# A change to a kernel

A Trainium2 kernel in raw Bass. Each change is traced through the code before it is run; then its result is given, and at the end why.

## The inputs

From the reference program:

~~~python
D_MODEL = 1024
BATCH = 1
SEQ = 512
DEPTH = 1
D_MIX = D_MODEL
D_HGRN = D_MIX // 2
HGRN_HEAD_DIM = 128
HGRN_HEADS = D_HGRN // HGRN_HEAD_DIM
HGRN_CHUNK = 64
D_ATTN = D_MIX - D_HGRN
ATTN_HEAD_DIM = 64
ATTN_HEADS = D_ATTN // ATTN_HEAD_DIM
DILATED_PATTERNS = ((128, 1), (512, 4), (2048, 16))
D_IN_PROJ = 4 * D_HGRN + 3 * D_ATTN
N_EXPERTS = 32
TOP_K = 4
D_EXPERT = D_MODEL
SWIGLU_ALPHA = 1.702
SWIGLU_LIMIT = 7.0
MOE_BLOCK = 128
NORM_EPS = 1e-6
kernel_name = 'hymba_hgrn2_dilated_moe_block'
_drawn_inputs = setup_inputs
def setup_inputs(seed: int = 0) -> dict:
    key = jax.random.key(seed)
    ks = jax.random.split(key, 16)
    f32 = jnp.float32
    nrm = lambda k, shape, scale: jax.random.normal(k, shape, f32) * scale
    return {
        'x': jax.random.normal(ks[0], (BATCH, SEQ, D_MODEL), f32),
        'norm1_g': 1.0 + nrm(ks[1], (DEPTH, D_MODEL), 0.02),
        'w_in': nrm(ks[2], (DEPTH, D_MODEL, D_IN_PROJ), D_MODEL ** -0.5),
        'hgrn_lb_logits': nrm(ks[3], (DEPTH + 1, D_HGRN), 0.5),
        'hgrn_norm_g': 1.0 + nrm(ks[4], (DEPTH, D_HGRN), 0.02),
        'attn_norm_g': 1.0 + nrm(ks[5], (DEPTH, D_ATTN), 0.02),
        'w_out': nrm(ks[6], (DEPTH, D_MIX, D_MODEL), D_MIX ** -0.5),
        'norm2_g': 1.0 + nrm(ks[7], (DEPTH, D_MODEL), 0.02),
        'router_w': nrm(ks[8], (DEPTH, D_MODEL, N_EXPERTS), D_MODEL ** -0.5),
        'router_b': nrm(ks[9], (DEPTH, N_EXPERTS), 0.01),
        'w_up': nrm(ks[10], (DEPTH, N_EXPERTS, D_MODEL, 2 * D_EXPERT), D_MODEL ** -0.5),
        'b_up': nrm(ks[11], (DEPTH, N_EXPERTS, 2 * D_EXPERT), 0.01),
        'w_down': nrm(ks[12], (DEPTH, N_EXPERTS, D_EXPERT, D_MODEL), D_EXPERT ** -0.5),
        'b_down': nrm(ks[13], (DEPTH, N_EXPERTS, D_MODEL), 0.01),
        'final_norm_g': 1.0 + nrm(ks[14], (D_MODEL,), 0.02),
    }
def setup_inputs(seed=0):
    import zlib
    import numpy as np
    out = dict(_drawn_inputs(seed))
    spreads = {}
    factors = {'hgrn_norm_g': 3.163, 'b_up': 8.0, 'b_down': 8.0, 'final_norm_g': 2.872}
    for name, (base, spread) in spreads.items():
        noise = np.random.default_rng([zlib.crc32(name.encode()), seed]).standard_normal(out[name].shape)
        drawn = base * np.exp(spread * noise) if base else spread * noise
        out[name] = __import__('jax').numpy.asarray(drawn.astype(out[name].dtype))
    for name, factor in factors.items():
        out[name] = (out[name] * factor).astype(out[name].dtype)
    return out
~~~

## The kernel

This version passes the check below. Parts that the changes do not touch are left out, as marked.

~~~python
import math
from contextlib import ExitStack
import numpy as np
import concourse.bass as bass
from concourse import mybir
F32 = mybir.dt.float32
F32R = mybir.dt.float32r
I32 = mybir.dt.int32
ALU = mybir.AluOpType
ACT = mybir.ActivationFunctionType
AX = mybir.AxisListType
P = 128
SEQ = 512
TT = SEQ // P
D = 1024
DK = D // P
HALF = D // 2
HH = 4
AH = 8
DH = HALF // AH
CH = 32
NCH = SEQ // CH
# ... lines 23 to 40 left out
def shape_constants():
# ... lines 42 to 48 left out
    blocks = []
    for delta in range(TT - 1, -1, -1):
# ... lines 51 to 54 left out
        blocks.append(np.where(count > 0, np.log(np.maximum(count, 1)) * DH ** 0.5, NEG))
    cols["pairs"] = np.concatenate(blocks, 1)
    cols["chunk_causal"] = ((p // CH == f // CH) & (p <= f)) * 1.0
    cols["chunk_go"] = np.broadcast_to((np.arange(SEQ) % CH != 0)[None, :], (P, SEQ)) * 1.0
# ... lines 59 to 69 left out
def hybrid_moe_block(nc, x, norm1_g, w_in, lb_logits, hgrn_g, attn_g, w_out, norm2_g, router_w,
# ... lines 71 to 78 left out
    with ctx:
        sems = {}
        def S(name):
            if name not in sems:
                sems[name] = ctx.enter_context(nc.semaphore(name))
            return sems[name]
# ... lines 85 to 121 left out
        V = at("v_rows", [P, TT, HALF])
        AQ = at("aq_T", [P, 4, SEQ])
        AK = at("ak_T", [P, 4, SEQ])
# ... lines 125 to 136 left out
        KDT = at("k_end_rows", [P, 2, TT, P])
# ... lines 138 to 154 left out
        osq = over("attn_sq", [P, TT, DH], fk0 + 20480)
        assert fk0 + 20480 + 1024 <= g0
        H2T = HT[:, 0:HH, :].rearrange("p k s -> p (k s)").rearrange("p (b k m) -> p b k m", b=2, m=P)
        H2 = over("h2_rows", [P, TT, D], v0)
        G2 = over("g2_rows", [P, D], v0 + 16384)
        bias_raw = over("bias_raw", [64, NF + D], v0 + 20480)
        LG = over("router_work", [P, 8, TT * NE], oa0)
        assert v0 + 20480 + 12288 <= oa0 and oa0 + 8192 <= hg0
        top[0] = hg0
        end = top[0] + 46 * 1024 + 512
        assert end <= nc.sbuf_usable_end, (end, nc.sbuf_usable_end)
        slot_at = [(hg0 if n < 6 else fk0 - 6 * 8192 if n < 9 else fk0 - RAW * 8192) + n * 8192 for n in range(RAW)]
        raw = [over(f"w_raw{n}", [P, NF], slot_at[n]) for n in range(RAW)]
        wl = [over(f"w_low{n}", [P, NF], slot_at[n], F32R) for n in range(RAW)]
        assert fk0 + 3 * 8192 <= g0
        wh = over("w_high", [P, SPL, NF], g0, F32R)
        assert g0 + SPL * 8192 <= hg0
        top[0] = shared
        XG = at("gathered", [P, D])
        xh = at("x_high", [P, DK, P], F32R)
        xl = at("x_low", [P, DK, P], F32R)
        gl0 = top[0]
        GL = at("glu", [P, D])
        LN = at("lin", [P, D])
        SG = at("sig", [P, D])
        ah = at("a_high", [P, DK, P], F32R)
        al0 = top[0]
        al = at("a_low", [P, DK, P], F32R)
        y0 = top[0]
        Y = at("y_rows", [P, D])
        BSU = at("bias_sel_up", [64, P], F32R)
        BSD = at("bias_sel_down", [64, P], F32R)
        BSU2 = at("bias_sel_up_half", [64, P], F32R)
        BSD2 = at("bias_sel_down_half", [64, P], F32R)
        ID = at("expert_ids", [P, NE + 1], I32)
        ES = at("bias_row_at", [64, NE + 1])
        small_row = at("small_row", [P, NE])
        IDXG = at("gather_rows", [P, 1], I32)
        IDXS = at("scatter_rows", [P, 1], I32)
        assert top[0] <= fk0 - 3 * 8192
        SEL = over("slot_sel", [P, TT, P], y0)
        FU = over("up_fold", [P, NF], gl0 + 4096, F32R)
        FY = over("down_fold", [P, D], y0, F32R)
        FM = over("fold", [P, P], fm0, F32R)
        items = over("item_work", [P, 2, MAXX, NE], gl0 + 4096)
        itw = over("block_work", [P, 1 + 2 * TT, NE], gl0 + 8192)
        itf2 = over("item_small", [P, MAXX], gl0 + 8192 + 1536)
        TA = over("turn_sel", [P, TOPK, TT, P], gl0 + 4096)
        TB = over("turn_vals", [P, TOPK, TT, NE, 2], gl0)
        TW = over("turn_work", [P, TOPK, TT, NE], al0)
        TP = over("turn_pos_work", [P, TOPK, TT, NE], al0 + 2048)
        XF = over("final_rows", [P, TT, D], shared)
        GF = over("final_g_rows", [P, D], shared + 16384)
        YF = over("final_out", [P, TT, D], shared + 16384 + 4096)
        PS = ctx.enter_context(nc.psum_tensor("psum", [P, 8, 512], F32))
        vec_T = small[:, 0:24]
        g1c, lbc, hgc, agc = small[:, 0:8], small[:, 8:16], small[:, 16:20], small[:, 20:24]
        ss1, r1 = small[:, 24:28], small[:, 28:32]
        lbe = small[:, 32:40]
        lbm, lbz, lb, oml = small[:, 40:44], small[:, 44:48], small[:, 48:52], small[:, 52:56]
        mx, nmx = small[:, 56:64], small[:, 64:72]
        den, rden = small[:, 72:80], small[:, 80:88]
        ss2, r2 = small[:, 88:92], small[:, 92:96]
        ssa, ra = small[:, 96:128], small[:, 128:160]
        dec = small[:, 160:192]
        rtmp = small[:, 192:224]
        top8 = small[:, 224:256].rearrange("p (t n) -> p t n", n=8)
        rt = small[:, 256:264].rearrange("p (a t) -> p a t", t=TT)
        itf = small[:, 264:280]
        warm = small[:, 280:283]
        key_col, rank, is_small, place = (small[0:NE, 112 + n:113 + n] for n in range(4))
        key_row, diag, perm = LG[:, 6, 0:NE], LG[:, 6, NE:2 * NE], LG[:, 6, 2 * NE:3 * NE + 1]
        twice = LG[:, 1, 0:2 * NE]
        turn_pos = small[:, 96:112]
        counts = small[:, 288:320]
        jobs = [("vec",)] + [("hT", k) for k in range(DK)]
        for g in ("f", "q", "v"):
            jobs += [(g, j) for j in range(4)]
        BETWEEN = ("g", "aq", "ak", "av")
        for h in range(HH):
            g = BETWEEN[h]
# ... lines 236 to 247 stand in the diff
        for i in range(TT + 2):
            jobs += [("x2", i, n) for n in range(2) if i < TT]
            jobs += [("h2T", i - 1, n) for n in range(2) if 1 <= i <= TT]
            jobs += [("lg", i - 2) for _ in range(1) if i >= 2]
        jobs += [("pos",)]
        number = {name: n for n, name in enumerate(jobs)}
        uses = [len([n for n in range(len(jobs)) if n % 8 == b]) for b in range(8)]
        bank_full = [S(f"bank_full{b}") for b in range(8)]
        bank_free = [S(f"bank_free{b}") for b in range(8)]
        def bank(*name):
            return PS[:, number[name] % 8, :]
        def full(eng, *name):
            n = number[name]
            eng.wait_ge(bank_full[n % 8], n // 8 + 1)
        def freed(eng, *name):
            n = number[name]
            eng.wait_ge(bank_free[n % 8], n // 8 + 1)
        def free_sem(*name):
            return bank_free[number[name] % 8]
        def full_sem(*name):
            return bank_full[number[name] % 8]
        GROUPS = {"f": 1, "g": 3, "q": 0, "v": 2, "aq": 4, "ak": 5, "av": 6}
        GORDER = ["f", "q", "v", "g", "aq", "ak", "av"]
        def used(eng, c):
            g = GORDER[c // 4]
            full(eng, g, 3 if g in ("v", "av") else c % 4)
        KB = {0: 0, 1: 512, 3: 896, 2: 1024}
        EOFF = [128 * i * (i + 1) // 2 for i in range(TT)]
        U = PS[:, 0:4, :]
        Yp = PS[:, 4:6, :]
        T = PS[:, 6:8, :].rearrange("p b (k m) -> p (b k) m", m=P)
        Tflat = PS[:, 6:8, :].rearrange("p b f -> p (b f)")
        Uflat = PS[:, 0:4, :].rearrange("p b (f two) -> p (b f) two", two=2)
        Yflat = PS[:, 4:6, :].rearrange("p b f -> p (b f)")
        raw_landed = [S(f"raw_landed{s}") for s in range(RAW)]
        wh_ready, wl_ready, chunk_used = S("wh_ready"), S("wl_ready"), S("chunk_used")
        t_full, t_free = S("t_full"), S("t_free")
        sel_ready, idxg_ready, idxs_ready = S("sel_ready"), S("idxg_ready"), S("idxs_ready")
        slot_ready, turns_ready = S("slot_ready"), S("turns_ready")
        gathered, acc_added, blocks_added = S("gathered"), S("acc_added"), S("blocks_added")
        xh_ready, ah_ready, bsu_ready, bsd_ready = S("xh_ready"), S("ah_ready"), S("bsu_ready"), S("bsd_ready")
        u_free, lin_ready, lin_clipped, a_ready = S("u_free"), S("lin_ready"), S("lin_clipped"), S("a_ready")
        y_ready, y_full = S("y_ready"), S("y_full")
        u_half, u_folded, y_half = S("u_half"), S("u_folded"), S("y_half")
        order_ready, ids_ready = S("order_ready"), S("ids_ready")
        class Chunks:
            def __init__(self, reg, mul, off):
                self.reg, self.mul, self.off = reg, mul, off
            def count(self, n, extra=0):
                return self.reg * self.mul + (self.off + n + extra)
            def slot(self, n, ring):
                return (self.off + n) % ring
            def turn(self, n, ring):
                return self.reg * (self.mul // ring) + (self.off + n) // ring
            def starts(self, n):
                return self.off + n if self.mul == 0 else NC + n
        CHUNKS = [("up", c) for c in range(UPC)] + [("down", c) for c in range(DNC)]
        FIRST = Chunks(0, 0, 0)
        SECOND = Chunks(0, 0, UPC)
        END = Chunks(0, 0, UPC + NC * (NE - 1))
        THIRD = Chunks(0, 0, UPC + NC)
        LAST = Chunks(0, 0, UPC + NC * (NE - 2))
        def big_chunks(i):
            return Chunks(i, 2 * NC, UPC + 2 * NC)
        def small_chunks(i):
            return Chunks(i, 2 * NC, UPC + 3 * NC)
        def over_chunks(j):
            return Chunks(j, NC, NC * NE)
        SEL0, SEL1, X0, TURNS, X1 = range(5)
        def use_a(e):
            return e * 2 + 5
        def use_x(e):
            return e * 2 + 2
        LAST_A = use_x(NE)
        OVER = LAST_A + 1
        block = ctx.enter_context(nc.Block())
        @block.sync
        def _(sp):
            xv = x.rearrange("(t p) d -> p t d", p=P)
            for i in range(TT):
# ... lines 328 to 350 left out
            sp.dma_start(X[:, :, :], xv).then_inc(S("x_again"), 16)
# ... lines 352 to 370 left out
            sp.wait_ge(S("attn_read"), AH)
# ... lines 372 to 473 left out
        def hgrn_exps(act, h):
# ... lines 475 to 484 left out
            act.activation(dec[:, NCH * b:NCH * (b + 1)], B[:, CH - 1::CH], ACT.Exp).then_inc(S("exps"), 1)
        @block.scalar
        def _(act):
# ... lines 488 to 526 left out
            for j in range(4):
                full(act, "v", j)
                act.activation(V[:, j, :], bank("v", j), ACT.Copy).then_inc(free_sem("v", j), 1)
            for c in range(12, 16):
                w_high(c)
            def projected(h, j):
# ... lines 533 to 536 left out
                else:
                    buf = {"aq": AQ, "ak": AK, "av": AV}[g]
# ... lines 539 to 541 left out
            def end_rows(h):
                full(act, "kdT", h)
                act.activation(KDT[:, h % 2, :, :], bank("kdT", h).rearrange("p (t m) -> p t m", m=P), ACT.Copy
# ... lines 545 to 559 left out
            for h in range(AH):
                for i in range(TT):
                    act.wait_ge(S("neg_max"), TT * h + i + 1)
                    s = E[:, h % 2, EOFF[i]:EOFF[i] + P * (i + 1)]
                    act.activation(s, s, ACT.Exp, bias=nmx[:, TT * (h % 2) + i:TT * (h % 2) + i + 1], scale=DH ** -0.5,
# ... lines 565 to 723 left out
        def _(dve):
# ... lines 725 to 781 left out
            def chunked(ap):
                return ap.rearrange("p (c s) -> p c s", s=CH)
            def decays(h):
# ... lines 785 to 790 left out
                mid = bc[:, :, CH // 2 - 1:CH // 2].broadcast_to([P, NCH, CH])
                end = bc[:, :, CH - 1:CH].broadcast_to([P, NCH, CH])
                dve.tensor_tensor(chunked(DE[:, :]), end, bc, ALU.subtract).then_inc(S("decays"), 1)
                dve.tensor_tensor(chunked(DD[:, :]), bc, mid, ALU.subtract).then_inc(S("decays"), 1)
                dve.wait_ge(S("decays"), 3 * h + 2)
                dve.tensor_scalar(DD[:, :], DD[:, :], 80.0, -80.0, ALU.min, ALU.max).then_inc(S("decays"), 1)
            def scaled(h):
                b = h % 2
                dve.wait_ge(S("exps"), 5 * h + 5)
                if h == 0:
                    freed(dve, "q", 3)
                for buf, by in ((QE, Q), (KE, K), (KD, K), (QB, Q)):
                    dve.tensor_tensor(buf[:, b, :], buf[:, b, :], by[:, h, :], ALU.mult).then_inc(S("qk_scaled"), 1)
            decays(0)
            scaled(0)
            for c in range(12, 16):
                w_low(c)
            for h in range(HH):
                b = h % 2
                full(dve, "sc", h)
                dve.scalar_tensor_tensor(A[:, b, :, :], bank("sc", h).rearrange("p (t m) -> p t m", m=P), 3e38,
                                         cst("chunk_causal").unsqueeze(1).broadcast_to([P, TT, P]), ALU.min, ALU.mult
                                         ).then_inc(free_sem("sc", h), 1)
                if h + 1 < HH:
                    decays(h + 1)
                if h == 0:
                    gate(0)
                for j in range(4):
                    full(dve, "kv", h, j)
                if h:
                    full(dve, "o", h - 1)
                for c in range(1, NCH):
                    kv = bank("kv", h, (c - 1) % 4)[:, (c - 1) // 4 * P:(c - 1) // 4 * P + P]
                    if c == 1:
                        ins = dve.tensor_copy(ST[:, 1, :], kv)
                    else:
                        ins = dve.scalar_tensor_tensor(ST[:, c, :], ST[:, c - 1, :],
                                                       dec[:, NCH * b + c - 1:NCH * b + c], kv, ALU.mult, ALU.add)
                    if c >= NCH - 4:
                        last = {NCH - 4: 3, NCH - 3: 0, NCH - 2: 1, NCH - 1: 2}[c]
                        ins.then_inc(free_sem("kv", h, last), 1)
                        if c < NCH - 1:
                            freed(dve, "kv", h, last)
                    else:
                        link(ins)
                if h + 1 < HH:
                    w_low(16 + 4 * h)
                    scaled(h + 1)
                    w_low(17 + 4 * h)
                if h == 0:
                    gate(1)
                    gate(2)
                if h + 1 < HH:
                    w_low(18 + 4 * h)
                full(dve, "ss", h)
                if h == 0:
                    freed(dve, "g", 0)
                dve.tensor_scalar(RM[:, :], bank("ss", h), 1.0 / P, EPS, ALU.mult, ALU.add).then_inc(free_sem("ss", h), 1)
                freed(dve, "ss", h)
                link(refined(R[:, :], RM[:, :], RN[:, :]))
                link(dve.tensor_tensor(R[:, :], R[:, :], G[:, h, :], ALU.mult))
                dve.tensor_tensor(G[:, h, :], bank("o", h), R[:, :], ALU.mult).then_inc(free_sem("o", h), 1)
                if h == 0:
                    gate(3)
                else:
                    freed(dve, "g", h)
                if h + 1 < HH:
                    w_low(19 + 4 * h)
            def masked_max(h):
                for i in range(TT):
                    full(dve, "qk", h, i)
                    n = TT * (h % 2) + i
                    if h >= 2:
                        full(dve, "pt", h - 2, 2)
                    dve.tensor_tensor_reduce(E[:, h % 2, EOFF[i]:EOFF[i] + P * (i + 1)], bank("qk", h, i)[:, 0:P * (i + 1)],
                                             cst("pairs")[:, (TT - 1 - i) * P:], 1.0, -3e38, ALU.add, ALU.max,
                                             mx[:, n:n + 1]).then_inc(free_sem("qk", h, i), 1)
                    freed(dve, "qk", h, i)
                    dve.tensor_scalar(nmx[:, n:n + 1], mx[:, n:n + 1], -DH ** -0.5, None, ALU.mult
                                      ).then_inc(S("neg_max"), 1)
            def add_share(*name):
                i, n = (name[1] // 2, name[1] % 2) if name[0] == "xa" else name[1:]
                full(dve, *name)
# ... lines 874 to 886 stand in the diff
                dve.tensor_copy(PTs[:, h % 2, 512:1024], bank("pt", h, 1)).then_inc(free_sem("pt", h, 1), 1)
                dve.wait_ge(S("probs"), TT * (h + 1))
                b = TT * (h % 2)
                link(dve.reciprocal(rden[:, b:b + TT], den[:, b:b + TT]))
                full(dve, "pv", h)
                dve.tensor_tensor(OA[:, :, h * DH:(h + 1) * DH], bank("pv", h)[:, 0:TT * DH].rearrange("p (t d) -> p t d", d=DH),
                                  spread(rden[:, b:b + TT], DH), ALU.mult).then_inc(free_sem("pv", h), 1)
                freed(dve, "pv", h)
# ... lines 895 to 900 stand in the diff
                oh = OA[:, :, h * DH:(h + 1) * DH]
                dve.tensor_tensor(oh, oh, spread(ra[:, TT * h:TT * (h + 1)], DH), ALU.mult).then_inc(S("attn_read"), 1)
            dve.wait_ge(S("bias_in"), 64)
            dve.tensor_copy(bias_hl[:, :], bias_raw[:, :]).then_inc(S("bias_high"), 1)
            dve.wait_ge(S("bias_high"), 1)
            link(dve.tensor_tensor(bias_hl[NE:2 * NE, :], bias_raw[NE:2 * NE, :], bias_hl[NE:2 * NE, :].bitcast(F32), ALU.subtract))
            for n in LATE_SHARES:
                add_share("xa", n)
            dve.wait_ge(S("g2_in"), 16)
            for i in range(TT + 2):
                if i < TT:
                    for n in range(2):
                        freed(dve, "xa", 2 * i + n)
                        add_share("x2", i, n)
                    dve.wait_ge(S("ss2"), i + 1)
                    r, mean = r2[:, i:i + 1], ss2[:, i:i + 1]
                    mean_eps(mean, mean, D)
                    link(refined(r, mean, rtmp[:, 0:1]))
                    dve.scalar_tensor_tensor(H2[:, i, :], X[:, i, :], r, G2[:, :], ALU.mult, ALU.mult
                                             ).then_inc(S("h2_rows"), 1)
                if 1 <= i <= TT:
                    full(dve, "h2T", i - 1, 0)
                    if i >= 3:
                        full(dve, "lg", i - 3)
                    dve.tensor_copy(H2T[:, (i - 1) % 2, 0:4, :], bank("h2T", i - 1, 0).rearrange("p (k m) -> p k m", m=P)
                                    ).then_inc(free_sem("h2T", i - 1, 0), 1)
                if i >= 2:
                    full(dve, "lg", i - 2)
                    tile = slice((i - 2) * NE, (i - 1) * NE)
                    dve.tensor_copy(LG[:, 0, tile], bank("lg", i - 2)[:, 0:NE]).then_inc(free_sem("lg", i - 2), 1)
                    freed(dve, "lg", i - 2)
                    link(dve.max(top8[:, i - 2, :], LG[:, 0, tile]))
            def lgv(n):
                return LG[:, n, :].rearrange("p (t e) -> p t e", e=NE)
            largest = top8[:, :, 0:1].broadcast_to([P, TT, NE])
            fourth = top8[:, :, TOPK - 1:TOPK].broadcast_to([P, TT, NE])
            dve.tensor_tensor(lgv(1), lgv(0), largest, ALU.subtract).then_inc(S("lg_shifted"), 1)
            link(dve.tensor_tensor(lgv(2), lgv(0), fourth, ALU.is_gt))
            link(dve.tensor_tensor(lgv(3), lgv(0), fourth, ALU.is_equal))
            link(dve.tensor_tensor_scan(LG[:, 4, :], cst("tile_go"), LG[:, 3, :], 0.0, ALU.mult, ALU.add))
            link(dve.tensor_reduce(rt[:, 0, :], lgv(2), AX.X, ALU.add))
            link(dve.tensor_scalar(rt[:, 0, :], rt[:, 0, :], -1.0, float(TOPK), ALU.mult, ALU.add))
            link(dve.tensor_tensor(lgv(4), lgv(4), spread(rt[:, 0, :], NE), ALU.is_le))
            link(dve.tensor_tensor(LG[:, 3, :], LG[:, 3, :], LG[:, 4, :], ALU.mult))
            link(dve.tensor_tensor(LG[:, 2, :], LG[:, 2, :], LG[:, 3, :], ALU.add))
            dve.memset(LG[:, 3, 0:NE], 0.0).then_inc(S("selected"), 1)
            dve.wait_ge(S("selected"), 1)
            dve.wait_ge(S("lg_exp"), 1)
            link(dve.tensor_tensor(LG[:, 1, :], LG[:, 1, :], LG[:, 2, :], ALU.mult))
            link(dve.tensor_reduce(rt[:, 1, :], lgv(1), AX.X, ALU.add))
            link(dve.reciprocal(rt[:, 1, :], rt[:, 1, :]))
            link(dve.memset(pos_t[:, :, :], -1.0))
            link(dve.memset(vals_t[:, :, :, :], 0.0))
            link(dve.tensor_tensor(vals_t[:, :, 0:NE, 1:2].rearrange("p t e o -> p t (e o)"), lgv(1), spread(rt[:, 1, :], NE), ALU.mult))
            full(dve, "pos")
            link(dve.scalar_tensor_tensor(LG[:, 5, :], bank("pos")[:, 0:TT * NE], 1.0, LG[:, 2, :], ALU.add, ALU.mult))
            link(dve.tensor_copy(counts, bank("pos")[:, TT * NE:TT * NE + NE]))
            link(dve.tensor_scalar(pos_t[:, :, 0:NE], lgv(5), -1.0, None, ALU.add))
            link(dve.tensor_tensor(vals_t[:, :, 0:NE, 0:1].rearrange("p t e o -> p t (e o)"), spread(cst("tok"), NE), pos_t[:, :, 0:NE], ALU.subtract))
            dve.wait_ge(S("rows_out"), 32 * TT)
            full(dve, "pos")
            dve.tensor_copy(CNT[:, 2:3], bank("pos")[:, 0:1]).then_inc(S("front_done"), 1)
            def order_experts():
                link(dve.scalar_tensor_tensor(key_row, counts, float(NE), cst("iota")[:, 0:NE], ALU.mult, ALU.subtract))
                link(dve.tensor_copy(twice[0:NE, :].rearrange("p (a e) -> p a e", a=2), ident[0:NE, 0:NE].unsqueeze(1).broadcast_to([NE, 2, NE])))
                link(dve.tensor_tensor(diag[0:NE, :], key_row[0:NE, :], ident[0:NE, 0:NE], ALU.mult))
                link(dve.tensor_reduce(key_col, diag[0:NE, :], AX.X, ALU.add))
                link(dve.tensor_scalar(diag[0:NE, 2:NE], key_row[0:NE, 2:NE], key_col, None, ALU.is_gt))
                link(dve.tensor_reduce(rank, diag[0:NE, 2:NE], AX.X, ALU.add))
                link(dve.tensor_scalar(is_small, rank, float(SMALLS), cst("free")[0:NE, 0:1], ALU.is_ge, ALU.mult))
                link(dve.tensor_scalar(place, rank, 2.0, 3.0, ALU.mult, ALU.add))
                link(dve.scalar_tensor_tensor(place, is_small, -float(2 * SMALLS + 1), place, ALU.mult, ALU.add))
                link(dve.tensor_scalar(place, place, cst("free")[0:NE, 0:1], cst("free")[0:NE, 1:2], ALU.mult, ALU.add))
                link(dve.tensor_scalar(perm[0:NE, :], cst("iota")[0:NE, 0:NE + 1], place, None, ALU.is_equal))
                dve.tensor_scalar(diag[0:NE, :], ident[0:NE, 0:NE], is_small, None, ALU.mult).then_inc(order_ready, 1)
                link(dve.tensor_scalar(BSU2[:, PH:P], ones[0:64, 0:PH], 0.0, None, ALU.mult))
                link(dve.tensor_scalar(BSD2[:, PH:P], ones[0:64, 0:PH], 0.0, None, ALU.mult))
                link(dve.tensor_copy(FM[PH:P, 0:PH], ident[PH:P, PH:P]))
                link(dve.tensor_copy(FM[PH:P, PH:P], ident[PH:P, 0:PH]))
            def ordered():
# ... lines 981 to 1136 left out
            overflow_items()
            nx = dve.value_load(CNT[0:1, 0:1], min_val=0, max_val=MAXX)
            with dve.Fori(0, MAXX) as j:
                with dve.If(nx > j):
                    ex = dve.value_load(CNT[0:1, bass.ds(j + MAXX, 1)], min_val=0, max_val=NE - 1)
                    q = over_chunks(j)
                    dve.wait_ge(blocks_added, j + NE + 1)
                    make_sel(ex, block_off[:, bass.ds(j, 1)])
                    slot_rows(j * 3 + OVER, 0)
                    x_low(j + NE)
                    for n in range(UPC):
                        split(q, n)
                    swiglu(j + NE)
                    a_low(j + NE)
                    for n in range(UPC, NC):
                        split(q, n)
            dve.wait_ge(S("gf_in"), 16)
            for i in range(TT):
                dve.wait_ge(S("ssf"), i + 1)
                mean_eps(ss1[:, i:i + 1], ss1[:, i:i + 1], D)
                link(refined(r1[:, i:i + 1], ss1[:, i:i + 1], rtmp[:, 0:1]))
                dve.scalar_tensor_tensor(YF[:, i, :], XF[:, i, :], r1[:, i:i + 1], GF[:, :], ALU.mult, ALU.mult
                                         ).then_inc(S("out_ready"), 1)
        @block.tensor
        def _(pe):
            def begin(*name):
                n = number[name]
                if n >= 8:
                    pe.wait_ge(bank_free[n % 8], n // 8)
                return bank(*name)
            def blocks_of(o):
                return o.rearrange("p (t m) -> p t m", m=P)
            def blocks(*name):
                return blocks_of(begin(*name))
            pe.wait_ge(S("c_in"), 16)
            pe.wait_ge(S("vec_in"), 64)
            pe.transpose(begin("vec")[:, 0:24], vec_rows[:, :], ident[0:24, 0:24]).then_inc(full_sem("vec"), 1)
            for k in range(DK):
                o = blocks("hT", k)
                for i in range(TT):
                    if i < TT // 2:
                        pe.wait_ge(S("xn"), i + 1)
                    else:
                        pe.wait_ge(S("xn_rest"), i + 1 - TT // 2)
                    ins = pe.transpose(o[:, i, :], XN[:, i, k * P:(k + 1) * P], ident)
                ins.then_inc(full_sem("hT", k), 1)
            def project(g, j):
                c = 4 * GORDER.index(g) + j
                rows = g in ("v", "av")
                pe.wait_ge(S("w_in_low"), c - j + 4 if rows else c + 1)
                o = begin(g, j)
                for k in range(DK):
                    if c == 0:
                        freed(pe, "hT", k)
                    for h_part, w_part in ((HL, WPH), (HX, WPH), (HX, WPL)):
                        if rows:
                            ins = pe.matmul(blocks_of(o), h_part[:, k, j * P:(j + 1) * P], w_part[:, :, k, :],
                                            start=(k == 0 and h_part is HL), stop=(k == DK - 1 and w_part is WPL))
                        else:
                            ins = pe.matmul(o, w_part[:, j, k, :], h_part[:, k, :],
                                            start=(k == 0 and h_part is HL), stop=(k == DK - 1 and w_part is WPL))
                ins.then_inc(full_sem(g, j), 1)
            for g in ("f", "q", "v"):
                for j in range(4):
                    project(g, j)
            def hgrn_inputs(h):
                b = h % 2
                pe.wait_ge(S("qk_scaled"), 4 * (h + 1))
                o = blocks("kdT", h)
                for i in range(TT):
                    ins = pe.transpose(o[:, i, :], KD[:, b, i * P:(i + 1) * P], ident)
                ins.then_inc(full_sem("kdT", h), 1)
                o = blocks("sc", h)
                for i in range(TT):
                    s = slice(i * P, (i + 1) * P)
                    ins = pe.matmul(o[:, i, :], KE[:, b, s], QE[:, b, s], start=True, stop=True)
                ins.then_inc(full_sem("sc", h), 1)
                if BETWEEN[h] != "av":
                    project(BETWEEN[h], 0)
                freed(pe, "kdT", h)
# ... lines 1217 to 1228 stand in the diff
            def hgrn_outputs(h):
                b = h % 2
                o = begin("o", h)
                freed(pe, "sc", h)
                freed(pe, "kv", h, 2)
                for i in range(TT):
                    s = slice(i * P, (i + 1) * P)
                    ins = pe.matmul(o[:, s], V[:, i, h * P:(h + 1) * P], A[:, b, i, :], start=(i == 0), stop=False,
                                    skip_group_check=True)
                for c in range(1, NCH):
                    s = slice(c * CH, (c + 1) * CH)
                    ins = pe.matmul(o[:, s], ST[:, c, :], QB[:, b, s], start=False, stop=(c == NCH - 1),
                                    skip_group_check=True)
                ins.then_inc(full_sem("o", h), 1)
                project(BETWEEN[h], 2)
                o = begin("ss", h)
                pe.wait_ge(S("o_sq"), h + 1)
                pe.matmul(o, ones, SQ[:, :], start=True, stop=True).then_inc(full_sem("ss", h), 1)
                project(BETWEEN[h], 3)
            for h in range(HH):
                hgrn_inputs(h)
                hgrn_outputs(h)
            def attn_scores(h):
                if h == 0:
                    for j in range(4):
# ... lines 1254 to 1264 stand in the diff
                        freed(pe, "o", h)
                    pe.wait_ge(S("w_out0"), 16)
                    pe.wait_ge(S("w_out1"), 16)
                i = n // 2
                o = begin("xa", n)
                for k in range(HH):
                    ins = pe.matmul(o, G[:, k, i * P:(i + 1) * P], Wb[:, n % 2, k, :], start=(k == 0), stop=(k == HH - 1))
# ... lines 1272 to 1281 stand in the diff
                    for kt in tiles:
                        for i in range(kt, TT):
                            a = KB[kt] - KB[tiles[0]] + (i - kt) * P
                            e0 = EOFF[i] + kt * P
                            ins = pe.transpose(o[:, a:a + P], E[:, h % 2, e0:e0 + P], ident)
                    ins.then_inc(full_sem("pt", h, c), 1)
                o = begin("pv", h)
                for c in range(3):
                    freed(pe, "pt", h, c)
                for i in range(TT):
                    for kt in range(i + 1):
                        a = KB[kt] + (i - kt) * P
# ... lines 1294 to 1299 stand in the diff
            for j in range(4):
                o = blocks("oT", j)
                for i in range(TT):
                    ins = pe.transpose(o[:, i, :], OA[:, i, j * P:(j + 1) * P], ident)
                ins.then_inc(full_sem("oT", j), 1)
            for j in range(4):
                freed(pe, "oT", j)
            pe.wait_ge(S("rw_in"), 16)
            pe.wait_ge(S("rb_in"), 16)
            for i in range(TT + 2):
                for n in range(2):
                    if i < TT:
                        o = begin("x2", i, n)
                        for k in range(HH, DK):
                            ins = pe.matmul(o, HT[:, k, i * P:(i + 1) * P], Wb[:, n, k, :], start=(k == HH), stop=(k == DK - 1))
                        ins.then_inc(full_sem("x2", i, n), 1)
                for n in range(2):
                    if 1 <= i <= TT:
                        pe.wait_ge(S("h2_rows"), i)
                        o = blocks("h2T", i - 1, n)
                        for k in range(4):
                            c = (4 * n + k) * P
                            ins = pe.transpose(o[:, k, :], H2[:, i - 1, c:c + P], ident)
                        ins.then_inc(full_sem("h2T", i - 1, n), 1)
                if i >= 2:
                    o = begin("lg", i - 2)[:, 0:NE]
                    for n in range(2):
                        freed(pe, "h2T", i - 2, n)
                    for k in range(DK):
                        pe.matmul(o, H2T[:, (i - 2) % 2, k, :], rw_sb[:, k, :], start=(k == 0), stop=False)
                    ins = pe.matmul(o, ones[0:1, :], rb_row[0:1, :], start=False, stop=True)
                    ins.then_inc(full_sem("lg", i - 2), 1)
            pe.wait_ge(S("selected"), 1)
            o = begin("pos")
            sel = LG[:, 2, :].rearrange("p (t e) -> p t e", e=NE)
            counts_of = o[:, 0:(TT + 1) * NE].rearrange("p (t e) -> p t e", e=NE)
            pe.matmul(o[:, 0:(TT + 1) * NE], cst("before"), LG[:, 2:4, :].rearrange("p n e -> p (n e)")[:, 0:(TT + 1) * NE],
                      start=True, stop=False, skip_group_check=True)
            for t in range(TT):
                ins = pe.matmul(counts_of[:, t + 1:, :], ones, sel[:, t:t + 1, :].broadcast_to([P, TT - t, NE]), start=False,
                                stop=(t == TT - 1), skip_group_check=True)
            ins.then_inc(full_sem("pos"), 1)
            def select(n, use, col):
                pe.wait_ge(sel_ready, n * TT + TT)
                pe.wait_ge(t_free, use)
                for i in range(TT):
                    ins = pe.matmul(Tflat[:, 0:2], SEL[:, i, :], vals_t[:, i, bass.ds(col, 1), :].rearrange("p a b -> p (a b)"),
                                    start=(i == 0), stop=(i == TT - 1))
                ins.then_inc(t_full, 1)
            def turns():
                pe.wait_ge(S("turn_sels"), 1)
                pe.wait_ge(t_free, TURNS)
                for i in range(TT):
                    for k in range(TOPK):
                        ins = pe.matmul(Tflat[:, 0:2 * NE], TA[:, k, i, :], TB[:, k, i, :, :].rearrange("p e o -> p (e o)"),
                                        start=(i + k == 0), stop=(i + k == TT + TOPK - 2))
                ins.then_inc(t_full, 1)
            def order():
                pe.wait_ge(order_ready, 1)
                pe.matmul(Yflat[:, 0:NE], cst("tok")[0:NE, 0:1].broadcast_to([NE, P]), perm[0:NE, 0:NE], start=True, stop=True)
                pe.matmul(Yflat[0:64, 64:64 + NE + 1], twice[0:NE, :], perm[0:NE, :], start=True, stop=True)
                pe.matmul(Yflat[:, 128:128 + NE], ones[0:NE, :], diag[0:NE, :], start=True, stop=True).then_inc(S("order_full"), 1)
            def x_transposed(g, use, rows=P):
                pe.wait_ge(gathered, (g + 1) * 16)
                pe.wait_ge(t_free, use)
                if rows < P:
                    pe.sem_inc(S("half_turns"), 1)
                for k in range(DK):
                    ins = pe.transpose(T[:, k, 0:rows], XG[0:rows, k * P:(k + 1) * P], ident[0:rows, 0:rows])
                ins.then_inc(t_full, 1)
            def a_transposed(q, use, rows=P):
                pe.wait_ge(a_ready, q + 1)
                pe.wait_ge(t_free, use)
                if rows < P:
                    pe.sem_inc(S("half_turns"), 1)
                for k in range(DK):
                    at_k = k // 2 * 2 * P + k % 2
                    ins = pe.transpose(T[:, k, 0:rows], GL[0:rows, at_k:at_k + 2 * P - 1:2], ident[0:rows, 0:rows])
                ins.then_inc(t_full, 1)
            def products(o, passes, width, first=False, last=False):
# ... lines 1380 to 1412 left out
            def down_chunk(q, m, c):
                pe.wait_ge(wl_ready, q.count(m, 1))
                s = q.slot(m, SPL)
                for t in range(2):
                    k, w = 2 * c + t, slice(t * D, (t + 1) * D)
# ... lines 1418 to 1428 left out
            def down_chunk_half(q, m, c):
                pe.wait_ge(wl_ready, q.count(m, 1))
                s = q.slot(m, SPL)
                for t in range(2):
                    k, w = 2 * c + t, slice(t * D, (t + 1) * D)
# ... lines 1434 to 1530 left out
~~~

## The check

Each version is built for the chip and then run in the instruction-level simulator with its race detector on. The run must end, and the outputs must be finite and agree with the reference within bounds. A version can fail by a data race, a semaphore race, a deadlock, NaN or inf, wrong values, a read of memory that it has not written, or a refusal by the build. The simulator fills memory that was never written with NaN and refuses most reads of bytes that still belong to an earlier tile.

## Change 1, to the kernel above

~~~diff
--- before.py
+++ after.py
@@ -236,12 +236,16 @@
             kv = [("kv", h, j) for j in range(4)]
             jobs += [("kdT", h), ("sc", h)] + ([(g, 0)] + kv if g != "av" else kv + [(g, 0)])
             jobs += [(g, 1), ("o", h), (g, 2), ("ss", h), (g, 3)]
-        jobs += [("qk", 0, i) for i in range(TT)]
+        def pair_scores(h):
+            return [("qk", g, i) for g in (h, h + 1) for i in range(TT)]
+        jobs += pair_scores(0)
+        SHARES = {1: 0, 2: 1, 3: 2, 4: 3, 5: 4, 6: 5}
         for h in range(AH):
-            if h + 1 < AH:
-                jobs += [("qk", h + 1, i) for i in range(TT)]
-            jobs += [("xa", n) for n in ([h - 1] if 1 <= h < AH - 1 else [])]
             jobs += [("pt", h, c) for c in range(3)] + [("pv", h)]
+            if h in SHARES:
+                jobs += [("xa", SHARES[h])]
+            if h % 2 == 0 and h + 2 < AH:
+                jobs += pair_scores(h + 2)
         LATE_SHARES = (2 * TT - 2, 2 * TT - 1)
         jobs += [("xa", n) for n in LATE_SHARES]
         jobs += [("oT", j) for j in range(4)]
@@ -874,13 +878,8 @@
                 dve.tensor_tensor(X[:, i, n * 512:(n + 1) * 512], X[:, i, n * 512:(n + 1) * 512], bank(*name), ALU.add
                                   ).then_inc(free_sem(*name), 1)
             masked_max(0)
+            masked_max(1)
             for h in range(AH):
-                if h + 1 < AH:
-                    masked_max(h + 1)
-                if 1 <= h < AH - 1:
-                    if h == 1:
-                        dve.wait_ge(S("x_again"), 16)
-                    add_share("xa", h - 1)
                 full(dve, "pt", h, 1)
                 if h >= 2:
                     full(dve, "pv", h - 2)
@@ -895,6 +894,12 @@
                 oh = OA[:, :, h * DH:(h + 1) * DH]
                 link(dve.tensor_tensor(osq[:, :, :], oh, oh, ALU.mult))
                 link(dve.tensor_reduce(ssa[:, TT * h:TT * (h + 1)], osq[:, :, :], AX.X, ALU.add))
+                if h in SHARES:
+                    if SHARES[h] == 0:
+                        dve.wait_ge(S("x_again"), 16)
+                    add_share("xa", SHARES[h])
+                if h + 2 < AH:
+                    masked_max(h + 2)
             mean_eps(ssa, ssa, DH)
             link(refined(ra, ssa, rtmp[:, 0:AH * TT]))
             for h in range(AH):
@@ -1217,12 +1222,13 @@
                 if h == 0:
                     for j in range(4):
                         freed(pe, "v", j)
-                for j in range(4):
-                    o = blocks("kv", h, j)
-                    r = slice(j * CH, (j + 1) * CH)
-                    for i in range(TT):
-                        ins = pe.matmul(o[:, i, :], KDT[r, b, i, :], V[r, i, h * P:(h + 1) * P], start=True, stop=True)
-                    ins.then_inc(full_sem("kv", h, j), 1)
+                kv = [blocks("kv", h, j) for j in range(4)]
+                for i in range(TT):
+                    for j in range(4):
+                        r = slice(j * CH, (j + 1) * CH)
+                        ins = pe.matmul(kv[j][:, i, :], KDT[r, b, i, :], V[r, i, h * P:(h + 1) * P], start=True, stop=True)
+                        if i == TT - 1:
+                            ins.then_inc(full_sem("kv", h, j), 1)
                 if BETWEEN[h] == "av":
                     project(BETWEEN[h], 0)
                 project(BETWEEN[h], 1)
@@ -1254,11 +1260,11 @@
                         freed(pe, "aq", j)
                         freed(pe, "ak", j)
                         freed(pe, "av", j)
-                r = slice(DH * (h % 2), DH * (h % 2) + DH)
                 for i in range(TT):
-                    ins = pe.matmul(begin("qk", h, i)[:, 0:(i + 1) * P], AQ[r, h // 2, i * P:(i + 1) * P],
-                                    AK[r, h // 2, 0:(i + 1) * P], start=True, stop=True)
-                    ins.then_inc(full_sem("qk", h, i), 1)
+                    for g in (h, h + 1):
+                        r = slice(DH * (g % 2), DH * (g % 2) + DH)
+                        pe.matmul(begin("qk", g, i)[:, 0:(i + 1) * P], AQ[r, h // 2, i * P:(i + 1) * P],
+                                  AK[r, h // 2, 0:(i + 1) * P], start=True, stop=True).then_inc(full_sem("qk", g, i), 1)
             def hgrn_share(n):
                 if n == 0:
                     for h in range(HH):
@@ -1272,10 +1278,6 @@
                 ins.then_inc(full_sem("xa", n), 1)
             attn_scores(0)
             for h in range(AH):
-                if h + 1 < AH:
-                    attn_scores(h + 1)
-                if 1 <= h < AH - 1:
-                    hgrn_share(h - 1)
                 pe.wait_ge(S("probs"), TT * (h + 1))
                 for c, tiles in enumerate(((0,), (1, 3), (2,))):
                     o = begin("pt", h, c)
@@ -1294,6 +1296,10 @@
                         ins = pe.matmul(o[:, i * DH:(i + 1) * DH], PTs[:, h % 2, a:a + P], AV[:, kt, h * DH:(h + 1) * DH],
                                         start=(kt == 0), stop=(kt == i))
                 ins.then_inc(full_sem("pv", h), 1)
+                if h in SHARES:
+                    hgrn_share(SHARES[h])
+                if h % 2 == 0 and h + 2 < AH:
+                    attn_scores(h + 2)
             for n in LATE_SHARES:
                 hgrn_share(n)
             pe.wait_ge(S("attn_read"), AH)
~~~

### Trace

1. The diff, hunk by hunk.
- Job list: scores are numbered in pairs of heads (8 jobs). `("xa", SHARES[h])` follows `("pv", h)`, and the next pair follows an even head. Every later bank number moves.
- DVE loop: `masked_max(1)` goes before the loop. `masked_max(h + 1)` and `add_share("xa", h - 1)` leave the loop top.
- DVE loop end: `add_share("xa", SHARES[h])`, then `masked_max(h + 2)`. It touches E, mx, nmx, X, bank_full and bank_free.
- PE kv: all four banks are begun first, with tile outer and row strip inner.
- PE `attn_scores(h)`: two heads interleaved over i, in eight banks.
- PE loop: scores and shares move from before the transposes to after pv.

2. kv hunk. With a non-av `g`, one head's jobs are kdT 0, sc 1, (g,0) 2, kv 3..6, (g,1) 7, o 8, (g,2) 9, ss 10, (g,3) 11. Could beginning kv 3 early wait on something that needs kv 0? For h=1 the kv numbers are 15..18 relative to head 0, and eight earlier are 7..10: (g,1), o, (g,2), ss of head 0. The DVE frees ss and o of head 0 before it enters h=1, where `full(dve, "kv", h, j)` stands. For h=3 the kv jobs are 38..41 and their predecessors 30..33: kv 3, (g,1), o and (g,2) of head 2, again earlier work. No cycle arises here.

3. kv operands. `KDT[r, b, i, :]` with r = 0:32, 32:64, 64:96, 96:128 puts the four j on different row tiles. The Trainium skill's PSUM page says that two TensorE writes from different row tiles of one tiling mode into one bank and quadrant collide. Here j selects `kv[j]`, four consecutive job numbers and so four different banks. Each full increment sits on the i=3 matmul of its own bank, and TensorE matmuls complete in program order, so it covers i=0..2. The waits on v and kdT stay ahead of the block. Closed.

4. Scores hunk. r = 0:64 for even g and 64:128 for odd g: two row tiles again. Let B be the number of `("qk", 0, 0)`. qk(0,i) is B+i and qk(1,i) is B+4+i, eight distinct banks modulo 8. `h // 2` serves both heads because h is even. PE order differs from job order inside the pair, but each bank receives only one of the eight jobs, so the counts hold. Closed.

5. E and max slots. `masked_max(2)` rewrites E half 0 and nmx 0..3 after `full(dve, "pt", 0, 2)`. PE began those transposes after `pe.wait_ge(S("probs"), TT * (h + 1))`, that is after the exps of head 0 read nmx. `masked_max(3)` is guarded likewise by pt(1,2). neg_max still counts 4 per head in head order.

6. New numbering, relative to B:
- 0..3 qk(0,i); 4..7 qk(1,i)
- 8,9,10 pt(0,c); 11 pv(0)
- 12..15 qk(2,i); 16..19 qk(3,i)
- 20,21,22 pt(1,c); 23 pv(1); 24 xa 0
- 25,26,27 pt(2,c); 28 pv(2); 29 xa 1; 30..37 qk(4,i), qk(5,i)

`begin` waits `bank_free[n % 8] >= n // 8`. Each job's release adds one to its bank, so job n needs the release of job n-8, whatever B is modulo 8.

7. First trip, h=0. pt(0,c) and pv(0) at 8..11 need qk(0,0..3), released by `masked_max(0)`. Then `attn_scores(2)` begins 12..15, which need 4..7 = qk(1,i), released by `masked_max(1)`, and 16..19, which need 8..11 = pt(0,c), pv(0). pt(0,1) and pv(0) are released by printed DVE lines in trip 0; the releases of pt(0,0) and pt(0,2) are on lines left out, and nothing printed makes them depend on later work. The DVE ends trip 0 with `masked_max(2)`, whose inputs 12..15 are filled. This trip can complete.

8. Trip h=1 on PE. pt(1,c) and pv(1) at 20..23 need 12..15 = qk(2,i), released by `masked_max(2)` at the end of DVE trip 0. Those proceed. Then `if h in SHARES: hgrn_share(SHARES[h])` gives `hgrn_share(0)`, with `o = begin("xa", n)` on job 24. It needs job 16 = qk(3,0) released.

9. Who releases qk(3,0)? The only printed increment is in `masked_max`: `mx[:, n:n + 1]).then_inc(free_sem("qk", h, i), 1)` with h=3. That call comes from `if h + 2 < AH: masked_max(h + 2)` in DVE trip 1. Immediately before it, in the same trip, stands `add_share("xa", SHARES[h])`, whose `full(dve, *name)` waits for job 24 to be full.

10. Can the DVE get past that wait another way? `bank_full` of that bank must reach the count that includes job 24. The earlier jobs 16, 8 and 0 in the bank supply one each, so the threshold is one short until the last xa 0 matmul increments. That matmul stands behind PE's `begin`. On PE, `bank_free` stands one short as well: jobs 0 and 8 are released, 16 is not. The DVE consumes its queue strictly in order, so `masked_max(3)` cannot run ahead. PE's wait stands in its own stream before the share's matmuls. A cycle closes: PE waits on the release of qk(3,0); the DVE waits on xa 0 before releasing it.

11. Does the old order show the arithmetic is sound? Before the change, jobs ran qk(0), qk(1), pt(0), pv(0), qk(2), xa 0, pt(1). xa 0 was relative 16, with predecessor 8 = pt(0,0), long released, and `masked_max(2)` preceded the share on the DVE. The old numbering has no such cycle, and the new one places qk(3,0) exactly eight before xa 0.

12. Remaining places. xa 1 at 29 needs 21 = pt(1,1), which is harmless. xa 2 follows pair 30..37 and pt/pv(3) at 38..41, so it is 42 and needs 34 = qk(5,0). `masked_max(5)` comes after `add_share("xa", 2)` in DVE trip 3, so the same cycle would recur there, though it is never reached.

13. Weighing. The row-tile regroupings and E reuse close. The bank cycle at xa 0 is independent of timing and certain on every schedule; it halts PE and the DVE before any output is formed. No printed line suggests an earlier race or bad read. The forecast is a deadlock in trip h=1 of the attention loop.

Verdict before the run: it deadlocks (chance of passing: 3 in 100).

### Result

The version deadlocked.

~~~text
DeadlockException: Deadlock detected!
simulate(): machine quiescent with 22 timeline(s) still parked — deadlock:
  Core 0: PE waits for ACT, ACT waits for PE.
  The program has branches, so an instruction said to be still to come may never run.
  Core 0: PE is stuck at I-4782 (Matmult, kernel.py:1277): bank_free5 (Sem113) is 10 and must be >= 11. ACT I-1515 (Activation, kernel.py:577) would add 1, but comes 11 instructions after I-1497, where ACT is stuck; 9 more instructions would add to it.
  Core 0: ACT is stuck at I-1497 (EventSemaphore, just before kernel.py:577): bank_full6 (Sem106) is 11 and must be >= 12. PE I-4791 (Matmult, kernel.py:1288) would add 1, but comes 8 instructions after I-4782, where PE is stuck; 8 more instructions would add to it.
  Core 0: SP is stuck at I-242 (DMACopy, kernel.py:376): attn_read (Sem172) is 0 and must be >= 8. DVE I-2897 (TensorTensor, kernel.py:907) would add 1, but comes 138 instructions after I-2698, where DVE is stuck; 7 more instructions would add to it.
  Core 0: PL is stuck at I-874 (Even
~~~

## Trying a fix

Steps 8 to 10 found this cycle. With B = 69, xa 0 is job 93 in bank 5, so PE needs bank_free5 at 11; it is 10 without qk(3,0), job 85. ACT waits for pt(2,0), job 94. The cut message omits the DVE's wait; masked_max must precede add_share.

~~~diff
--- before.py
+++ after.py
@@ -895,10 +895,10 @@
                 link(dve.tensor_tensor(osq[:, :, :], oh, oh, ALU.mult))
                 link(dve.tensor_reduce(ssa[:, TT * h:TT * (h + 1)], osq[:, :, :], AX.X, ALU.add))
+                if h + 2 < AH:
+                    masked_max(h + 2)
                 if h in SHARES:
                     if SHARES[h] == 0:
                         dve.wait_ge(S("x_again"), 16)
                     add_share("xa", SHARES[h])
-                if h + 2 < AH:
-                    masked_max(h + 2)
             mean_eps(ssa, ssa, DH)
             link(refined(ra, ssa, rtmp[:, 0:AH * TT]))
~~~

The swap releases qk(3,0), qk(5,0) and qk(7,0) before the DVE waits for xa 0, xa 2 and xa 4. The new risk is qk(5,3), which needs xa 1 released, and qk(7,3), which needs xa 3. Each is the last score of its pair on PE, so the preceding masked_max can finish. Job numbers and counts stay. A race hidden behind the deadlock, or a dependency in a left-out line, remains possible. Chance of passing: 88 in 100.

The patched version passed the check.

The run confirms that the swap ends the deadlock and that no second fault appears in the simulator; the patched version was not run on a chip. The patch cures the fault and keeps every hunk of the change. The swap also acts in even trips, where the cycle does not need it: qk(5,3) and qk(7,3) now wait for a share that follows a `masked_max`. No run tested the kv or score regrouping alone.

## Why change 1 failed

The deciding rule comes from `begin`: a job needs the release of the job eight before it, and an engine that owes that release must not first wait for the new job to be full. Before the change `masked_max(h + 1)` stood ahead of the share on the DVE, and xa 0 followed a transpose job around the ring. The waits are real semaphore waits, so a chip would hang too (not run).

The trace in hindsight. The forecast was right, and steps 8 to 10 decided it. One remark in step 1 is false: "Every later bank number moves". Both job lists begin with qk(0), qk(1), pt(0), pv(0), qk(2), so pt(0,c), pv(0) and qk(2,i) keep relative 8 to 15; both hold 32 qk jobs and six early shares, so the jobs from `LATE_SHARES` on keep their numbers too. The forecast does not rest on it.

Step 7 left the releases of pt(0,0) and pt(0,2) open; the stop at xa 0, beyond the jobs that need them, shows that they happened. Step 11's "long released" for pt(0,0) rests on left-out ACT lines. Step 12 names xa 2 but not xa 4, relative 60, which needs 52 = qk(7,0) and has the same cycle; neither place was reached. The patched version has the same numbering but runs `masked_max(h + 2)` first, so it lacks the fault at all three.

To carry over. When jobs on rotating PSUM banks are renumbered, take each job's predecessor one ring back and check that its release does not wait, directly or through another engine, for the new job or for anything that comes after it. Check this for every job, because loop parity can change the order from one trip to the next.
